# A change to a kernel

A Trainium2 kernel in Tile. Each change is traced through the code before it is run; then its result is given, and at the end why.

## The inputs

From the reference program:

~~~python
D_MODEL = 1024
BATCH = 1
SEQ = 1024
DEPTH = 1
GLA_HEADS = 4
GLA_DK = D_MODEL // 2
GLA_DV = D_MODEL
GLA_HK = GLA_DK // GLA_HEADS
GLA_HV = GLA_DV // GLA_HEADS
GLA_RANK = 16
GLA_TAU = 16.0
GLA_CHUNK = 64
SB_HEADS = 8
SB_WIDTH = D_MODEL
SB_HD = SB_WIDTH // SB_HEADS
SB_BLOCK = 128
N_BRANCH = 2
EPS = 1e-6
SPLIT_SIZES = [GLA_DK, GLA_DK, GLA_DV, GLA_DV, GLA_RANK,
               SB_WIDTH, SB_WIDTH, SB_WIDTH, SB_WIDTH, N_BRANCH * D_MODEL]
SPLIT_IDX = [int(v) for v in np.cumsum(SPLIT_SIZES)[:-1]]
IN_COLS = int(sum(SPLIT_SIZES))
kernel_name = "gla_stickbreaking_gated_hybrid"
_drawn_inputs = setup_inputs
def setup_inputs(seed: int = 0) -> dict:
    key = jax.random.key(seed)
    ks = jax.random.split(key, 12)
    f = jnp.float32
    x = jax.random.normal(ks[0], (BATCH, SEQ, D_MODEL), f)
    norm_g = 1.0 + 0.02 * jax.random.normal(ks[1], (D_MODEL,), f)
    w_in = jax.random.normal(ks[2], (D_MODEL, IN_COLS), f) * D_MODEL ** -0.5
    w_dec_up = jax.random.normal(ks[3], (GLA_RANK, GLA_DK), f) * GLA_RANK ** -0.5
    b_dec = 0.1 * jax.random.normal(ks[4], (GLA_DK,), f)
    gla_norm_g = 1.0 + 0.02 * jax.random.normal(ks[5], (GLA_HV,), f)
    w_pa = jax.random.normal(ks[6], (GLA_DV, D_MODEL), f) * GLA_DV ** -0.5
    w_pb = jax.random.normal(ks[7], (SB_WIDTH, D_MODEL), f) * SB_WIDTH ** -0.5
    b_gate = 0.01 * jax.random.normal(ks[8], (N_BRANCH * D_MODEL,), f)
    w_o = jax.random.normal(ks[9], (D_MODEL, D_MODEL), f) * D_MODEL ** -0.5
    final_g = 1.0 + 0.02 * jax.random.normal(ks[10], (D_MODEL,), f)
    return {"x": x, "norm_g": norm_g, "w_in": w_in, "w_dec_up": w_dec_up, "b_dec": b_dec,
            "gla_norm_g": gla_norm_g, "w_pa": w_pa, "w_pb": w_pb, "b_gate": b_gate,
            "w_o": w_o, "final_g": final_g}
def setup_inputs(seed=0):
    import zlib
    import numpy as np
    out = dict(_drawn_inputs(seed))
    spreads = {}
    factors = {'norm_g': 3.724, 'b_dec': 4.247, 'gla_norm_g': 23.771, 'b_gate': 27.805, 'final_g': 8.518}
    for name, (base, spread) in spreads.items():
        noise = np.random.default_rng([zlib.crc32(name.encode()), seed]).standard_normal(out[name].shape)
        drawn = base * np.exp(spread * noise) if base else spread * noise
        out[name] = __import__('jax').numpy.asarray(drawn.astype(out[name].dtype))
    for name, factor in factors.items():
        out[name] = (out[name] * factor).astype(out[name].dtype)
    return out
~~~

## The kernel

This version passes the check below. Parts that the changes do not touch are left out, as marked.

~~~python
import math
from contextlib import ExitStack
import concourse.bass as bass
import concourse.tile as tile
from concourse import mybir
from concourse._compat import with_exitstack
from concourse.masks import make_identity
F32 = mybir.dt.float32
F32R = mybir.dt.float32r
AF = mybir.ActivationFunctionType
ALU = mybir.AluOpType
PSUM = bass.MemoryType.PSUM
P = 128
T = 1024
D = 1024
KB = D // P
NT = T // P
HALF = 512
EPS = 1e-6
GLA_H = 4
SB_H = 8
DV = 256
# ... lines 23 to 25 left out
RANK = 16
C_GQ, C_GK, C_GV, C_GG, C_GR = 0, 512, 1024, 2048, 3072
C_SQ, C_SK, C_SV, C_SG, C_MA, C_MB = 3088, 4112, 5136, 6160, 7184, 8208
SB_PLAN = [0, 0, 0, 1, 0, 0, 1, 0]
BANKS = {"pp": 3, "z": 2}
WARM = (13, 4)
GLA_AT = 63
EDGE = 224
SCRATCH = 1024
class Line:
    def __init__(self, items):
        self.items = list(items)
    def run(self, n=None):
        while self.items and (n is None or n > 0 or not self.items[0][1]):
            f, unit = self.items.pop(0)
            f()
            if unit and n is not None:
                n -= 1
class Pairs:
    def __init__(self, jobs, late):
# ... lines 46 to 55 stand in the diff
            nxt = self.jobs[i + 1] if i + 1 < len(self.jobs) else None
            if u == 0:
                self.jobs[i]["split"][3]()
            elif nxt and u in (2, 4, 6):
                nxt["split"][u // 2 - 1]()
            if u == 1 and i + 2 < len(self.jobs):
                self.jobs[i + 2]["load"]()
            due = self.late.pop(0) if self.late else None
            self.jobs[i]["unit"](u)
            if due:
                due()
            self.at += 1
            if n is not None:
                n -= 1
@with_exitstack
def hybrid_layer(ctx: ExitStack, tc: tile.TileContext, x, norm_g, w_in, w_up, b_dec,
                 gla_g, w_pa, w_pb, b_gate, w_o, final_g, out):
    nc = tc.nc
# ... lines 74 to 76 left out
    edge = ctx.enter_context(tc.tile_pool(name="edge", bufs=1, side="right"))
    edge.tile([P, EDGE // 4], F32, tag="edge", name="edge")
    const = ctx.enter_context(tc.tile_pool(name="const", bufs=1))
    dram = ctx.enter_context(tc.tile_pool(name="dram", bufs=1, space=bass.MemoryType.DRAM))
    ps = ctx.enter_context(tc.tile_pool(name="ps", bufs=2, space=PSUM))
    sw = ctx.enter_context(tc.tile_pool(name="sw", bufs=3, reuse_waits="tile"))
    ev = ctx.enter_context(tc.tile_pool(name="ev", bufs=5, reuse_waits="tile"))
    hp = ctx.enter_context(tc.tile_pool(name="hp", bufs=1, side="right", reuse_waits="tile"))
    def dram_set(nm, count, shape, dt=F32):
        return [dram.tile(shape, dt, tag=f"{nm}{i}", name=f"d_{nm}{i}") for i in range(count)]
    d_q, d_k = (dram_set(nm, SB_H, [P, 2, T]) for nm in "qk")
    d_v = dram_set("v", SB_H, [P, NT, 2, P])
    d_sg = dram_set("sg", SB_H, [P, T])
    d_osb = dram_set("osb", SB_H, [P, T])
    d_gq, d_gk, d_e1, d_e2 = (dram_set(nm, GLA_H, [P, T]) for nm in ("gq", "gk", "e1", "e2"))
    d_gv = dram_set("gv", GLA_H, [P, NT, 2, DV])
    d_gg = dram_set("gg", GLA_H, [P, 2, T])
    d_ogl = dram_set("ogl", 2, [P, 2, GLA_H, T])
    d_ga, d_gb, d_ma = (dram_set(nm, KB, [P, T]) for nm in ("ga", "gb", "ma"))
    d_a21 = dram_set("a21", 2, [P, 4, HALF])
    d_t = dram_set("t", 8, [P, 4, HALF])
    d_s = {nm: dram_set("s" + nm, 2, [P, 2, HALF]) for nm in ("S3", "A22")}
    ident = const.tile([P, P], F32, tag="ident", name="ident")
    make_identity(nc, ident)
    warm = ps.tile([P, HALF], F32, tag="av", name="warm", bufs=1)
    def keep_warm(n):
        for _ in range(n):
# ... lines 104 to 108 left out
    def load_cols(vrow):
# ... lines 110 to 112 left out
        pt = ps.tile([P, HALF], F32, tag="tr", name="vcol_ps")
        nc.tensor.transpose(pt[:, 0:22], vrow, ident[0:22, 0:22])
        nc.vector.tensor_copy(vcol, pt[:, 0:22])
    def split(src, hi, lo, eng=nc.vector):
        nc.scalar.activation(hi, src, AF.Copy)
        eng.tensor_sub(lo, src, hi.bitcast(F32))
    def half(n):
        return slice(n * HALF, (n + 1) * HALF)
    def raw_tile():
        return sw.tile([P, KB, DV], F32, tag="raw", name="raw", bufs=2)
    def w_tile(s):
        return sw.tile([P, KB, P], F32R, tag="w" + s, name="w" + s)
    def load_w(w, c0, eng=nc.vector, raw=None):
        raw = raw_tile()[:, :, 0:P] if raw is None else raw
        nc.sync.dma_start(raw, w[:, c0:c0 + P].rearrange("(k p) c -> p k c", p=P))
        hi, lo = w_tile("h"), w_tile("l")
        split(raw, hi, lo, eng)
        return hi, lo
    def load_w256(w, c0):
        raw = raw_tile()
        nc.sync.dma_start(raw, w[:, c0:c0 + DV].rearrange("(k p) c -> p k c", p=P))
        res = []
        for i in range(2):
            hi, lo = (w_tile(s).rearrange("p k c -> p (k c)").rearrange("p (k c) -> p k c", c=DV) for s in "hl")
            split(raw[:, 4 * i:4 * i + 4], hi, lo)
            res.append((hi, lo))
        return res
    def proj_t(w, quads, n, tag="pp"):
        whi, wlo = w
        pt = ps.tile([P, HALF], F32, tag=tag, name=tag, bufs=BANKS[tag])
# ... lines 143 to 149 left out
    def proj_n(ws, quads, tb, n=DV, early=False):
        pt = ps.tile([P, HALF], F32, tag="pp", name="pp", bufs=3)
        cs = slice(tb % 4 * P, (tb % 4 + 1) * P)
        ops = {}
        for kb in range(KB):
            q = quads[tb // 4, kb % 2]
            h_, l_ = q[0][:, kb // 2, cs], q[1][:, kb // 2, cs]
            whi, wlo = ws(kb)
            ops[kb] = (h_, whi), (h_, wlo), (l_, whi)
        order = ([(kb, i) for half_ in ((0, 2, 1, 3), (4, 6, 5, 7)) for i in (0, 2, 1) for kb in half_] if early else
                 [(kb, i) for kb in range(KB) for i in range(3)])
        for k, (kb, i) in enumerate(order):
            nc.tensor.matmul(pt[:, 0:n], *ops[kb][i], start=k == 0, stop=k == 3 * KB - 1)
        return pt[:, 0:n]
    def rows_of(ws):
        return lambda kb: (ws[kb // 4][0][:, kb % 4], ws[kb // 4][1][:, kb % 4])
    def rstd_of(ssq, inv_n, r):
        nc.vector.tensor_scalar(r, ssq, inv_n, EPS, op0=ALU.mult, op1=ALU.add)
        nc.gpsimd.tensor_tensor(r, r, nhalf, op=ALU.pow)
    def pair_job(w, c0, evict, before=None):
        t = {}
        def load():
            raw = raw_tile()
            nc.sync.dma_start(raw, w[:, c0:c0 + DV].rearrange("(k p) c -> p k c", p=P))
            b = raw.rearrange("p (j two) (e c) -> p two e j c", two=2, c=P)
            tt = sw.tile([P, 4, 4, P], F32, tag="tt", name="tt", bufs=1)
            t2, t1, t3, t4 = (tt[:, i] for i in range(4))
# ... lines 177 to 180 left out
            t["b"], t["tt"] = b, tt
        def two(nm, src):
            hi, lo = (w_tile(s).rearrange("p k c -> p (k c)").rearrange("p (e j c) -> p e j c", e=2, c=P)
                      for s in "hl")
            split(src, hi, lo)
            for e in range(2):
                t[nm[e]] = (hi[:, e], lo[:, e])
        def b22():
            hi, lo = (sw.tile([P, 4, P], F32R, tag="d" + s, name="d" + s, bufs=1) for s in "hl")
            split(t["b"][:, 1, 1], hi, lo)
            t["B22"] = hi, lo
        splits = [lambda: two(("B11", "B21"), t["b"][:, :, 0]), lambda: two(("T2", "T1"), t["tt"][:, 0:2]),
                  b22, lambda: two(("T3", "T4"), t["tt"][:, 2:4])]
        def product(bank, b, a, first=False):
            if first:
                t[bank] = ps.tile([P, HALF], F32, tag="pp", name="pp", bufs=3)
            pt, (bh, bl), (ah, al) = t[bank], t[b], comb[a]
            for j in range(4):
                nc.tensor.matmul(pt, bh[:, j], ah[:, j], start=first and j == 0, stop=False, skip_group_check=True)
                nc.tensor.matmul(pt, bh[:, j], al[:, j], start=False, stop=False, skip_group_check=True)
                nc.tensor.matmul(pt, bl[:, j], ah[:, j], start=False, stop=j == 3, skip_group_check=True)
        def keep(nm, bank):
            t[nm] = ev.tile([P, HALF], F32, tag="f", name="f")
            nc.scalar.activation(t[nm], t[bank], AF.Copy)
        def unit(u):
            if before:
                before(u)
            if u == 0:
                product("x", "B11", "A11", first=True)
                keep("s1", "x")
            elif u == 1:
                product("y", "B21", "A12", first=True)
                evict(0, 0, t["y"], t["s1"])
            elif u == 2:
                product("x", "T2", "S2")
                keep("s2", "x")
            elif u == 3:
                product("z", "T1", "S1", first=True)
                keep("s5", "z")
            elif u == 4:
                product("x", "T3", "S3")
                evict(1, 1, t["x"], t["s5"])
            elif u == 5:
                product("z", "B22", "S4")
                evict(1, 0, t["z"], t["s2"])
            else:
                product("x", "T4", "A22")
                evict(0, 1, t["x"], None)
        return lambda: {"load": load, "split": splits, "unit": unit}
    def total(bank, add):
        if add is None:
            return bank
        nc.vector.tensor_add(add, bank, add)
        return add
    def stage():
        return ev.tile([P, 2, HALF], F32R, tag="o", name="o", bufs=3)
    def quarter(pool, nm, tag):
        return tuple(pool.tile([P, 4, HALF], F32R, tag=tag + s, name=nm + s, bufs=1) for s in "hl")
    SIDE = {(0, 0): "a11", (0, 1): "a12", (1, 1): "a22"}
    def quads_in(last_pool, nm):
        q = {k: quarter(hp, nm + tag, tag) for k, tag in SIDE.items()}
        q[1, 0] = quarter(last_pool, nm + "a21", "a21")
        return q
    a21b = ctx.enter_context(tc.tile_pool(name="a21b", bufs=1, side="right", reuse_waits="tile"))
    s_ctx = ExitStack()
    sp = s_ctx.enter_context(tc.tile_pool(name="sp", bufs=1, side="right", reuse_waits="tile"))
    SLOTS = ["a21h", "a21l", "s1h", "s1l", "s3h", "s3l", "s4h", "s4l"]
    def slot(i, shape, name, dt=F32):
        n = math.prod(shape[1:])
        return ((a21b if i < 2 else sp).tile([P, 4, HALF], dt, tag=SLOTS[i], name=name, bufs=1)
                .rearrange("p a b -> p (a b)")[0:shape[0], 0:n])
    a21_ctx = ExitStack()
    a21p = a21_ctx.enter_context(tc.tile_pool(name="a21p", bufs=1, side="right", reuse_waits="tile"))
    hq = quads_in(a21p, "h")
    comb = {"A11": hq[0, 0], "A12": hq[0, 1], "A22": hq[1, 1]}
    rcode = const.tile([P, NT, RANK], F32, tag="rcode", name="rcode")
    VR = DV + RANK
    vst = {}
    vend = const.tile([P, SB_H, NT], F32, tag="vend", name="vend")
    def store_v(key, i, tb):
        if tb % 2:
            nc.sync.dma_start(d_gv[i][:, tb - 1:tb + 1], vst.pop((key, tb // 2)).bitcast(F32))
    def v_stage(key, tb):
        if tb % 2 == 0:
# ... lines 265 to 283 stand in the diff
            nc.sync.dma_start(raw[:, :, DV:VR], rows[:, C_GR:C_GR + RANK].rearrange("(k p) c -> p k c", p=P))
            return raw, hi, lo
        xss, rs = {}, {}
        def norm_a(tb):
            ssq = p0.tile([P, 1], F32, tag="ssq", name="ssq")
            xs = xss[tb] = p0.tile([P, D], F32, tag="xs", name="xs")
            nc.scalar.activation(xs, xts[tb], AF.Square, accum_out=ssq)
            r = rs[tb] = p0.tile([P, 1], F32, tag="r", name="r")
            rstd_of(ssq, 1.0 / D, r)
        def by_parity(a):
            return a.rearrange("p (j two c) -> p two j c", two=2, c=P)
        def norm_b(tb, g=None):
            out_, in_, gain = ((xss[tb], xts[tb], gb) if g is None else
                               (by_parity(a)[:, g] for a in (xss[tb], xts[tb], gb)))
            nc.vector.scalar_tensor_tensor(out_, in_, rs[tb], gain, op0=ALU.mult, op1=ALU.mult)
        ws0 = [load_vr(0)]
        load_x(1)
# ... lines 301 to 306 stand in the diff
            split(pt[:, 0:DV], st[:, 0], st[:, 1])
            store_v(0, 0, tb)
            nc.vector.tensor_copy(rcode[:, tb], pt[:, DV:VR])
        def turn_x(tb, gs=(0, 1)):
            xs = by_parity(xss[tb])
            for g in gs:
                pt = ps.tile([P, HALF], F32, tag="tr", name="tr")
                for j in range(4):
                    nc.tensor.transpose(pt[:, j * P:(j + 1) * P], xs[:, g, j], ident)
                cs = slice(tb % 4 * P, (tb % 4 + 1) * P)
                q = hq[tb // 4, g]
                split(pt.rearrange("p (a b) -> p a b", a=4), q[0][:, :, cs], q[1][:, :, cs])
        with tc.manual_schedule(engines={mybir.EngineType.Activation, mybir.EngineType.DVE}):
            norm_a(0)
            (raw0, hi0, lo0), (raw1, hi1, lo1) = ws0
            norm_b(0, 0)
            norm_b(0, 1)
            xs = by_parity(xss[0])
            pts = []
            for g in range(2):
                pt = ps.tile([P, HALF], F32, tag="tr", name="tr")
                for j in range(4):
                    nc.tensor.transpose(pt[:, j * P:(j + 1) * P], xs[:, g, j], ident)
                pts.append(pt.rearrange("p (a b) -> p a b", a=4))
                nc.scalar.activation(hq[0, g][0][:, :, 0:P], pts[g], AF.Copy)
            nc.vector.tensor_copy(hi0, raw0)
            keep_warm(WARM[1])
            for g in range(2):
                nc.vector.tensor_sub(hq[0, g][1][:, :, 0:P], pts[g], hq[0, g][0][:, :, 0:P].bitcast(F32))
            norm_a(1)
            nc.vector.tensor_sub(lo0, raw0, hi0.bitcast(F32))
            nc.scalar.activation(hi1, raw1, AF.Copy)
            norm_b(1, 0)
            nc.vector.tensor_sub(lo1, raw1, hi1.bitcast(F32))
            norm_b(1, 1)
            ws0 = [w[1:] for w in ws0]
            for tb in range(1, NT):
                if tb + 1 < NT:
                    norm_a(tb + 1)
                turn_x(tb)
# ... lines 347 to 420 stand in the diff
            o = stage()
            split(v, o[:, 0], o[:, 1])
            nc.sync.dma_start(dst[2 * i + J][:, :, half(n)], o.bitcast(F32))
        return pair_job(w_in, c0 + i * DV, evict)
    def gqk_pair(c0, i, scale, d_e, dst):
        es = {}
        def before(u):
            if u in (0, 3, 4, 5):
                J, n = {0: (0, 0), 3: (1, 1), 4: (1, 0), 5: (0, 1)}[u]
                es[J, n] = ev.tile([P, HALF], F32, tag="f", name="f")
                nc.sync.dma_start(es[J, n], d_e[2 * i + J][:, half(n)])
        def evict(J, n, bank, add):
            h, e = 2 * i + J, es.pop((J, n))
            nc.vector.scalar_tensor_tensor(e, total(bank, add), scale, e, op0=ALU.mult, op1=ALU.mult)
            nc.sync.dma_start(dst[h][:, half(n)], e)
        return pair_job(w_in, c0 + i * DV, evict, before)
    def silu(v, dst):
        o = stage().bitcast(F32)
        nc.scalar.activation(o[:, 0], v, AF.Sigmoid)
        nc.vector.tensor_mul(o[:, 1], v, o[:, 0])
        nc.sync.dma_start(dst, o[:, 1])
    def gg_pair(h):
        return pair_job(w_in, C_GG + h * DV,
                        lambda J, n, bank, add: silu(total(bank, add), d_gg[h][:, J, half(n)]))
    def merge_pair(c0, i, dst):
        def evict(J, n, bank, add):
            if add is None:
                add = ev.tile([P, HALF], F32, tag="f", name="f")
                nc.scalar.activation(add, bank, AF.Copy)
            else:
                total(bank, add)
            nc.sync.dma_start(dst[2 * i + J][:, half(n)], add)
        return pair_job(w_in, c0 + i * DV, evict)
    def merge_gate(o, src, b0, eb, n):
        nc.sync.dma_start(o, src[eb][:, half(n)])
        nc.scalar.activation(o, o, AF.Sigmoid, bias=vcol[:, b0 + eb:b0 + eb + 1])
    def sg_pair(i):
        return pair_job(w_in, C_SG + i * DV,
                        lambda J, n, bank, add: silu(total(bank, add), d_sg[2 * i + J][:, half(n)]))
    def sv_pair(i):
        held = []
        def evict(J, n, bank, add):
            if add is None:
                add = ev.tile([P, HALF], F32, tag="f", name="f")
                nc.scalar.activation(add, bank, AF.Copy)
            else:
                total(bank, add)
            h = 2 * i + J
            nc.vector.tensor_copy(vend[:, h, 4 * n:4 * n + 4], add[:, P - 1:HALF:P])
            held.append((J, n, h, add))
# ... lines 471 to 473 left out
        def diff(J, n, h, add):
            d = ev.tile([P, HALF], F32, tag="f", name="f")
            nc.vector.tensor_sub(d[:, 1:HALF], add[:, 0:HALF - 1], add[:, 1:HALF])
            if n:
                nc.vector.tensor_sub(d[:, 0:1], vend[:, h, 3:4], add[:, 0:1])
            else:
                nc.vector.tensor_scalar(d[:, 0:1], add[:, 0:1], -1.0, None, op0=ALU.mult)
            def turn():
                pt = ps.tile([P, HALF], F32, tag="tr", name="tr")
                for b in range(4):
                    nc.tensor.transpose(pt[:, b * P:(b + 1) * P], d[:, b * P:(b + 1) * P], ident)
                o = stage()
                split(pt, o[:, 0], o[:, 1])
                for e in range(2):
                    nc.sync.dma_start(d_v[h][:, 4 * n:4 * n + 4, e],
                                      o[:, e].bitcast(F32).rearrange("p (b c) -> p b c", c=P))
            late.append(turn)
# ... lines 491 to 505 stand in the diff
    nc.sync.dma_start(wup, w_up)
    wst = dq.tile([P, GLA_H * P], F32R, tag="wst", name="wst")
    rst = dq.tile([P, T], F32R, tag="rst", name="rst")
    rmask = dq.tile([P, T], F32, tag="rmask", name="rmask")
    nc.gpsimd.memset(wst.bitcast(F32), 0.0)
    nc.gpsimd.memset(rst.bitcast(F32), 0.0)
    nc.gpsimd.memset(rmask, 1.0)
    nc.gpsimd.memset(ch3(rmask)[:, :, 0:1], 0.0)
    U, E = {}, {}
    def stack(dst, src, rows):
        for r0, part in zip((0, 32, 64), rows):
            if part == "h":
                nc.scalar.activation(dst[r0:r0 + RANK], src, AF.Copy)
        r0 = 32 * rows.index("l")
        nc.vector.tensor_sub(dst[r0:r0 + RANK], src, dst[0:RANK].bitcast(F32))
    def code(n):
        if n == 0:
            stack(wst, wup, "hlh")
        pt = ps.tile([P, HALF], F32, tag="tr", name="tr")
# ... lines 525 to 527 left out
    def logit(h):
        U[h], E[h] = (dq.tile([P, T], F32, tag=t, name=t, bufs=2) for t in "ue")
        for n in range(2):
            pt = ps.tile([P, HALF], F32, tag="tr", name="tr")
            nc.tensor.matmul(pt, wst[:, h * P:(h + 1) * P], rst[:, half(n)], start=True, stop=True)
            nc.vector.tensor_scalar(U[h][:, half(n)], pt, vcol[:, 16 + h:17 + h], None, op0=ALU.add)
# ... lines 534 to 539 left out
    def decay_d(h):
        nc.vector.scalar_tensor_tensor(E[h], U[h], 0.0, E[h], op0=ALU.min, op1=ALU.subtract)
    def decay_e(h):
        nc.vector.tensor_tensor_scan(U[h], rmask, E[h], 0.0, op0=ALU.mult, op1=ALU.add)
# ... lines 544 to 555 left out
    manual = ExitStack()
    manual.enter_context(tc.manual_schedule(engines={mybir.EngineType.Activation, mybir.EngineType.DVE}))
    for jobs in djobs:
        for fn, h in jobs:
            fn(h)
        pairs.run(1)
    dq_ctx.close()
    wt = {}
    tq_ctx = ExitStack()
    tq = tq_ctx.enter_context(tc.tile_pool(name="tq", bufs=4, reuse_waits="tile"))
    def t_load(k, two):
        if two == 0:
            wt[k] = tq.tile([P, 4, HALF], F32, tag="t", name="t")
        rows = slice((2 * (k % 4) + two) * P, (2 * (k % 4) + two + 1) * P)
        if k < 4:
            for e in range(2):
                nc.sync.dma_start(wt[k][:, 2 * two + e].rearrange("p (i c) -> p i c", c=P),
                                  w_pb[rows].rearrange("p (i e c) -> p e i c", e=2, c=P)[:, e])
        else:
            nc.sync.dma_start(wt[k][:, 2 * two:2 * two + 2], w_o[rows].rearrange("p (h c) -> p h c", h=2))
    def t_sum(k, i):
        dst, x1, x2_ = ((0, 1, 0), (1, 3, 1), (3, 3, 0), (2, 2, 3))[i]
        nc.vector.tensor_sub(wt[k][:, dst], wt[k][:, x1], wt[k][:, x2_])
    def t_store(k, i):
        nc.sync.dma_start(d_t[k][:, 2 * i:2 * i + 2], wt[k][:, 2 * i:2 * i + 2])
    tjobs = [[] for _ in range(GLA_AT - len(djobs))]
    for k in range(8):
        at = 4 * k
        for i in range(2):
            tjobs[at + i].append((t_load, (k, i)))
            tjobs[at + 9 + i].append((t_store, (k, i)))
        for i in range(4):
            tjobs[at + 6 + i // 2].append((t_sum, (k, i)))
    for jobs in tjobs:
        pairs.run(1)
        for fn, args in jobs:
            fn(*args)
    manual.close()
    tq_ctx.close()
    gl_ctx = ExitStack()
    gv = gl_ctx.enter_context(tc.tile_pool(name="gv", bufs=2, reuse_waits="tile"))
# ... lines 597 to 604 left out
    steps = [(h, b) for h in range(GLA_H) for b in range(NT)]
    def split2(src, shape, tag, bufs=2):
        hi = gv.tile(shape, F32R, tag=tag + "h", name=tag + "h", bufs=bufs)
        lo = gv.tile(shape, F32R, tag=tag + "l", name=tag + "l", bufs=bufs)
        split(src, hi, lo)
        return hi, lo
    def gl_head(h):
        ends = ebl[:, h].rearrange("p (b two) -> p b two", two=2)
        fac = gv.tile([P, 3, NT, 2], F32, tag="fac", name="fac")
# ... lines 614 to 619 left out
    def gl_half(h, m):
# ... lines 621 to 625 left out
        nc.gpsimd.tensor_mul(ch3(q2), ch3(qe),
                             gh[h]["fac"][:, 1, 4 * m:4 * m + 4].rearrange("p b two -> p (b two)")
                             .unsqueeze(2).to_broadcast([P, 8, CH]))
        ghalf[h, m] = {"qe": qe, "q2": q2, "ke": ke}
    def gl_load(h, b):
        v = gv.tile([P, 2, DV], F32R, tag="v", name="v", bufs=3)
        nc.sync.dma_start(v.bitcast(F32), d_gv[h][:, b])
# ... lines 633 to 635 left out
    def gl_local(h, b):
        t, q, fac = gblk[h, b], ghalf[h, b // 4], gh[h]["fac"]
        c = b % 4 * P
        ts = slice(c, c + P)
        a = am[b % 2]
        pa = ps.tile([P, HALF], F32, tag="z", name="pa")
        nc.tensor.matmul(pa[0:CH, 0:P], q["ke"][:, c:c + CH], q["q2"][:, ts], start=True, stop=True)
# ... lines 643 to 647 left out
        if b:
            t["qs"] = split2(q["q2"][:, ts], [P, P], "qs")
        if b + 1 < NT:
            k2 = gv.tile([P, 2, CH], F32, tag="k2", name="k2", bufs=1)
            nc.vector.tensor_mul(k2, ch3(q["ke"][:, ts]),
                                 fac[:, 0, b].unsqueeze(2).to_broadcast([P, 2, CH]))
            pt = ps.tile([P, HALF], F32, tag="tr", name="tr")
            nc.tensor.transpose(pt[:, 0:P], k2.rearrange("p two t -> p (two t)"), ident)
            t["kn"] = split2(pt[:, 0:P], [P, P], "kn")
    def mm3(dst, a, b, start=True, stop=True):
        nc.tensor.matmul(dst, a[0], b[0], start=start, stop=False)
        nc.tensor.matmul(dst, a[0], b[1], start=False, stop=False)
        nc.tensor.matmul(dst, a[1], b[0], start=False, stop=stop)
    def gl_out(h, b):
        t, st_ = gblk[h, b], gh[h]
        if b + 1 < NT:
            pu = ps.tile([P, HALF], F32, tag="z", name="pu")
            mm3(pu[:, 0:DV], t["kn"], t["v"])
        po = ps.tile([P, HALF], F32, tag="av", name="po", bufs=1)
        mm3(po[:, 0:DV], t["am"], t["v"], stop=b == 0)
        if b:
            mm3(po[:, 0:DV], t["qs"], st_["Ss"], start=False)
        if b == 0:
            S = st_["S"] = gv.tile([P, DV], F32, tag="S", name="S", bufs=1)
            nc.vector.tensor_copy(S, pu[:, 0:DV])
        elif b + 1 < NT:
            S = st_["S"]
            nc.vector.scalar_tensor_tensor(S, S, st_["fac"][:, 2, b, 0:1], pu[:, 0:DV],
                                           op0=ALU.mult, op1=ALU.add)
        if b + 1 < NT:
            st_["Ss"] = split2(S, [P, DV], "Ss", 1)
        on = t["on"] = gv.tile([P, DV], F32, tag="on", name="on", bufs=1)
        ssq = gv.tile([P, 1], F32, tag="ssq", name="ssq")
        nc.scalar.activation(on, po[:, 0:DV], AF.Square, accum_out=ssq)
        r = gv.tile([P, 1], F32, tag="r", name="r")
        rstd_of(ssq, 1.0 / DV, r)
        nc.vector.tensor_scalar(on, po[:, 0:DV], r, None, op0=ALU.mult)
    def gl_gate(h, b):
        t = gblk.pop((h, b))
        pt = ps.tile([P, HALF], F32, tag="tr", name="tr")
        for j in range(2):
            js = slice(j * P, (j + 1) * P)
            nc.tensor.transpose(pt[:, js], t["on"][:, js], ident)
        for j in range(2):
            js = slice(j * P, (j + 1) * P)
            nc.vector.scalar_tensor_tensor(t["g"][:, j], pt[:, js], vcol[:, 20 + j:21 + j], t["g"][:, j],
                                           op0=ALU.mult, op1=ALU.mult)
        o = stage()[:, :, 0:DV].rearrange("p s (e c) -> p s e c", e=2)
        split(t["g"], o[:, 0], o[:, 1])
# ... lines 697 to 700 left out
    pairs.run(4)
    gl_load(*steps[1])
    gl_local(*steps[0])
    pairs.run(2)
    for s, (h, b) in enumerate(steps):
# ... lines 706 to 712 left out
        pairs.run(4)
# ... lines 714 to 716 left out
    pairs.run(3)
    gl_gate(*steps[-1])
    gl_ctx.close()
    sl_ctx, sr_ctx = ExitStack(), ExitStack()
    sl = sl_ctx.enter_context(tc.tile_pool(name="sl", bufs=2, reuse_waits="tile"))
    qts, kts, vts = {}, {}, {}
    def load_head(h):
        kts[h] = sl.tile([P, 2, T], F32R, tag="k", name="k")
        nc.sync.dma_start(kts[h].bitcast(F32), d_k[h])
        vts[h] = [sl.tile([P, NT // 2, 2, P], F32R, tag="v", name="v", bufs=3) for _ in range(2)]
        for i, v in enumerate(vts[h]):
            nc.sync.dma_start(v.bitcast(F32), d_v[h][:, 4 * i:4 * i + 4])
    def load_q(h, m):
        if m < 2:
            t = sw.tile([P, 4, P], F32R, tag="d" + "hl"[m], name="q", bufs=1).rearrange("p a c -> p (a c)")
# ... lines 732 to 734 left out
        nc.sync.dma_start(t.bitcast(F32), d_q[h][:, :, m * DV:(m + 1) * DV])
        for e in range(2):
            qts[h, 2 * m + e] = t[:, :, e * P:(e + 1) * P]
    steps = [(h, i) for h in range(SB_H) for i in range(NT)]
    pairs.run(7 * len(pairs.jobs) - 4 - pairs.at)
    hq[1, 0] = quarter(a21b, "ha21", "a21")
    for i in range(2):
        nc.sync.dma_start(hq[1, 0][i].bitcast(F32), d_a21[i])
    load_head(0)
    pairs.run()
    for m in range(3):
        load_q(0, m)
    s_ctx.close()
    sb = sr_ctx.enter_context(tc.tile_pool(name="sb", bufs=2, side="right", reuse_waits="tile"))
# ... lines 749 to 753 left out
    wraw = raw_tile()
    near = [(sw.tile([P, 4 * HALF], F32R, tag="tt", name="ath", bufs=1),
             sw.tile([P, 4 * HALF], F32R, tag="raw", name="atl", bufs=2)),
            tuple(sb.tile([P, 13 * P], F32R, tag="at" + s, name="at" + s, bufs=1) for s in "hl")]
    near = [[a[:, 0:13 * P].rearrange("p (b c) -> p b c", c=P) for a in pair] for pair in near]
    far = [sb.tile([P, 4, HALF], F32R, tag="af" + s, name="af" + s, bufs=1) for s in "hl"]
# ... lines 760 to 762 left out
    def scores(h, i):
# ... lines 764 to 766 left out
        om = bets[h, i] = sb.tile([P, T], F32, tag="be", name="be", bufs=4)
        npc = 1 if L <= HALF else 2
        w = L // npc
        for pc in reversed(range(npc)):
            zt = ps.tile([P, HALF], F32, tag="z", name="z")
            n = max(w, 2 * P)
            ksl = slice(pc * w, pc * w + n)
# ... lines 774 to 779 left out
    def turn(h, i):
        be = bets.pop((h, i))
        g, q = divmod(i, 4)
        L = (i + 1) * P
        def go(tag, keys, dst):
            pt = ps.tile([P, HALF], F32, tag=tag, name=tag, bufs=BANKS.get(tag, 2))
            for b, k in enumerate(keys):
                c = T - L + k * P
                nc.tensor.transpose(pt[:, b * P:(b + 1) * P], be[:, c:c + P], ident)
            split(pt[:, 0:len(keys) * P].rearrange("p (a b) -> p a b", a=len(keys)), *dst)
        go("tr", range(4 * g, i + 1), [a[:, q:4 * q + 1:3] for a in near[g]])
        if g:
            go("pp", range(4), [a[:, :, q * P:(q + 1) * P] for a in far])
    def values(h, g):
# ... lines 794 to 796 left out
        pav = ps.tile([P, HALF], F32, tag="av", name="av", bufs=1)
        ops = [(k, pav, far[0][:, k], far[1][:, k]) for k in range(4)] if g else []
# ... lines 799 to 802 left out
        for s, (k, out_, ah, al) in enumerate(ops):
            vh, vl = (v[k // 4][:, k % 4, e] for e in range(2))
            first, last = s == 0, s == len(ops) - 1
# ... lines 806 to 814 left out
    def reload_dma(srcs, key, ns=(0, 1)):
        raw = raws[key] = raw_tile().rearrange("p a b -> p (a b)")[:, 0:2 * len(ns) * HALF].rearrange(
            "p (e t) -> p e t", e=2)
        for e, s in enumerate(srcs):
            nc.sync.dma_start(raw[:, e], s[:, ns[0] * HALF:(ns[-1] + 1) * HALF])
    def reload_split(quads, key, j, ns=(0, 1)):
        raw = raws.pop(key)
# ... lines 822 to 827 left out
    def load(w, c0, key):
        def go():
            raw = wk.pop(0) if wk else None
            ws[key] = load_w(w, c0, raw=raw)
            if raw is not None:
                wk.append(raw)
# ... lines 834 to 850 left out
    def o_dma(n):
        def go():
            for e in range(2):
                nm = f"a{n + 1}{e + 1}"
                oq[n, e] = quarter(a21b if nm == "a21" else hp, "o" + nm, nm)
                for i in range(2):
                    nc.sync.dma_start(oq[n, e][i].bitcast(F32), d_ogl[e][:, i, :, half(n)])
        return (go, False)
    line = [gate_load(6), gate_load(7), gate(6, 0), gate(7, 0), o_dma(0), gate(6, 1), pa_load(0), gate(7, 1), o_dma(1),
# ... lines 860 to 863 left out
    st = Line(line)
# ... lines 865 to 887 left out
    px = ctx.enter_context(tc.tile_pool(name="px", bufs=1, side="right", reuse_waits="tile"))
    pq = ctx.enter_context(tc.tile_pool(name="pq", bufs=1, reuse_waits="tile"))
# ... lines 890 to 892 left out
    mo = mo_ctx.enter_context(tc.tile_pool(name="mo", bufs=1, reuse_waits="tile"))
# ... lines 894 to 912 left out
    def sums(pre, js, nms, eng):
        for j in js:
            for nm in nms:
                x1, x2_, fn, where = {"S1": ("A21", "A22", ALU.add, None), "S3": ("A11", "A21", ALU.subtract, "A21"),
                                      "S2": ("S1", "A11", ALU.subtract, "A11" if pre else "A22"),
                                      "S4": ("A12", "S2", ALU.subtract, "A12")}[nm]
                dst = oraw[pre + where, j] if where else mo_tile("A22" if pre == "" else "N", j)
                eng.tensor_tensor(dst, oraw[pre + x1, j], oraw[pre + x2_, j], op=fn)
                oraw[pre + nm, j] = dst
    def o_load(nm, tag="raw"):
        raw = (raw_tile().rearrange("p k c -> p (k c)") if tag == "raw" else
               sw.tile([P, 4, 4, P], F32, tag="tt", name="tt", bufs=1).rearrange("p q a c -> p (q a c)"))
# ... lines 925 to 929 left out
        elif core in WQ:
# ... lines 931 to 941 left out
    def o_ends(nm, js):
        if nm not in op:
            op[nm] = (in_w() if nm == "bT3" else quarter(po[0], "wT4", "ad") if nm == "T4" else
                      place(PLACES[nm], nm))
        if isinstance(js, int):
            src = oraw[nm, js] if (nm, js) in oraw else oraw[nm][:, js]
            return (*(a[:, js] for a in op[nm]), src)
        i = js[0]
        hi, lo = op[nm][i] if isinstance(op[nm], list) else (a[:, 2 * i:2 * i + 2] for a in op[nm])
        return hi, lo, oraw[nm][:, 2 * i:2 * i + 2]
    def o_hi(nm, js):
        hi, _, src = o_ends(nm, js)
        nc.scalar.activation(hi, src, AF.Copy)
    def o_lo(nm, js):
        hi, lo, src = o_ends(nm, js)
# ... lines 957 to 992 left out
    def a_product(u, i):
        a, b_ = (op["b" + nm] for nm in PRODUCTS[u])
        first = u in (0, 1, 3)
        if u in (1, 3):
            za[i] = (ps.tile([P, HALF], F32, tag="av", name="za", bufs=1) if u == 3 and i == 3 else
                     ps.tile([P, HALF], F32, tag="pp", name="pp", bufs=3))
        bank = za[i] if u in (1, 3, 5) else xa[i]
# ... lines 1000 to 1004 left out
    OUT = {1: (0, 0, "A11", "A11"), 4: (1, 1, "A22", "N"), 5: (1, 0, "A12", "A12"), 6: (0, 1, "A21", "A21")}
# ... lines 1006 to 1024 left out
    def a_merge(u, i):
        if u not in OUT:
            return
        _, _, nm, where = OUT[u]
        o = gates.pop((u, i))
        bank = xa[i] if u in (4, 6) else za[i]
        if u != 6:
            t = kept["z", i] if u == 4 else kept[i]
            nc.vector.tensor_add(t, bank, t)
            bank = t
# ... lines 1035 to 1040 left out
    py = []
# ... lines 1042 to 1052 left out
        for J in range(2):
# ... lines 1054 to 1072 left out
        for nm, js in parts.get(k, []):
            o_hi(nm, js)
    def los(k):
        for nm, js in parts.get(k, []):
# ... lines 1077 to 1084 left out
    manual = ExitStack()
    manual.enter_context(tc.manual_schedule(engines={mybir.EngineType.Activation, mybir.EngineType.DVE,
                                                     mybir.EngineType.PE}))
# ... lines 1088 to 1109 left out
    def fresh_bank():
        return ps.tile([P, HALF], F32, tag="pp", name="pp", bufs=3)
    def add(n, t, J, bank):
# ... lines 1113 to 1115 left out
        junk = ps.tile([P, HALF], F32, tag="av", name="junk", bufs=1)
# ... lines 1117 to 1134 left out
        n, J = WHERE[u]
        add(n, t, J, zb.pop(t) if u in (1, 4) else zb[t] if u == 3 else xb[t])
# ... lines 1137 to 1153 left out
    def item(u, t):
        if u in (1, 3):
            zb[t] = fresh_bank()
        bank = zb[t] if u in (1, 3, 4) else xb[t]
# ... lines 1158 to 1163 left out
    for k, it in enumerate(items):
# ... lines 1165 to 1178 left out
        if k == 13:
            mo_ctx.close()
            po.append(ctx.enter_context(tc.tile_pool(name="po", bufs=1, side="right", reuse_waits="tile")))
            py.append(ctx.enter_context(tc.tile_pool(name="py", bufs=1, reuse_waits="tile")))
# ... lines 1183 to 1188 left out
def kernel(**inputs):
# ... lines 1190 to 1193 left out
    arrays, args = {}, []
    for name in _INS:
        a = np.ascontiguousarray(inputs[name])
        arrays[f"in_{name}_dram"] = a
        args.append(nc.dram_tensor(f"in_{name}_dram", a.shape, mybir.dt.from_np(a.dtype),
                                   kind="ExternalInput").ap())
    args.append(nc.dram_tensor("out_0_dram", (1, T, D), F32, kind="ExternalOutput").ap())
# ... lines 1201 to 1204 left out
~~~

## The check

Each version is built for the chip and then run in the instruction-level simulator with its race detector on. The run must end, and the outputs must be finite and agree with the reference within bounds. A version can fail by a data race, a semaphore race, a deadlock, NaN or inf, wrong values, a read of memory that it has not written, or a refusal by the build. The simulator fills memory that was never written with NaN and refuses most reads of bytes that still belong to an earlier tile. Tile gives a tile its slot at its first write; tiles of one tag take their slots in the order in which the code first writes them, while other ready work may be reordered; a deadlock over slots is found when the kernel is built.

## Change 1, to the kernel above

~~~diff
--- before.py
+++ after.py
@@ -46,10 +46,7 @@
         self.jobs = [j() for j in jobs]
         self.late = late
         self.at = 0
-        for j in self.jobs[:2]:
-            j["load"]()
-        for s in range(3):
-            self.jobs[0]["split"][s]()
+        self.first = [j["load"] for j in self.jobs[:2]] + self.jobs[0]["split"][:3]
     def run(self, n=None):
         while self.at < 7 * len(self.jobs) and (n is None or n > 0):
             i, u = divmod(self.at, 7)
@@ -265,19 +262,49 @@
             vst[key, tb // 2] = (stage().rearrange("p a b -> p (a b)")
                                  .rearrange("p (t s c) -> p t s c", t=2, s=2))
         return vst[key, tb // 2][:, tb % 2]
+    VH = 3 * DV // 2
+    VPRODUCTS = [("A11", "B11"), ("A12", "B21"), ("A22", "T4"), ("S1", "T1"), ("S2", "T2"), ("S4", "B22"), ("S3", "T3")]
+    vq, vsp = {}, {}
+    def vq_tile(nm):
+        if nm == "B11":
+            t = sw.tile([P, 4, 4, P], F32, tag="tt", name="vq", bufs=1).rearrange("p a b c -> p (a b c)")
+        elif nm in ("B22", "T2", "s5", "p7"):
+            return vw.tile([P, 4, VH], F32, tag="s5" if nm == "T2" else nm, name=nm)
+        else:
+            t = raw_tile().rearrange("p k c -> p (k c)")
+        return t[:, 0:4 * VH].rearrange("p (j c) -> p j c", c=VH)
+    def vq_load(nm):
+        vq[nm] = vq_tile(nm)
+        c0 = C_GV + DV + (nm[2] == "2") * VH
+        nc.sync.dma_start(vq[nm], w_in[:, c0:c0 + VH].rearrange("(j two p) c -> two p j c", two=2, p=P)[nm[1] == "2"])
+    def vq_split(u, jp):
+        src = vq[VPRODUCTS[u][1]][:, 2 * jp:2 * jp + 2]
+        hi, lo = (w_tile(s).rearrange("p k c -> p (k c)")[:, 0:2 * VH].rearrange("p (j c) -> p j c", c=VH) for s in "hl")
+        split(src, hi, lo)
+        vsp[u, jp] = hi, lo
+    def vq_sum(nm):
+        x1, x2_, where = {"T1": ("B12", "B11", "B11"), "T2": ("B22", "T1", None), "T4": ("B21", "T2", "B21"),
+                          "T3": ("B22", "B12", "B12")}[nm]
+        dst = vq[where] if where else vq_tile(nm)
+        nc.vector.tensor_sub(dst, vq[x1], vq[x2_])
+        vq[nm] = dst
+    def whole(dst, q, j):
+        nc.gpsimd.tensor_add(dst, q[0][:, j].bitcast(F32), q[1][:, j].bitcast(F32))
+    VW_AT = {4: (0, 0), 5: (0, 1), 6: (1, 0)}
+    w11 = None
     with tc.tile_pool(name="p0", bufs=3, reuse_waits="tile") as p0:
         gb = p0.tile([P, D], F32, tag="gb", name="gb", bufs=1)
         xts, xpair = {}, {}
         def load_x(tb):
             if tb % 2 == 0:
-                xpair[tb // 2] = slot(tb // 2, [P, 2 * D], "xt")
+                xpair[tb // 2] = slot((4, 5, 2, 3)[tb // 2], [P, 2 * D], "xt")
             xts[tb] = xpair[tb // 2][:, tb % 2 * D:(tb % 2 + 1) * D]
             nc.sync.dma_start(xts[tb], x2[tb * P:(tb + 1) * P, :])
         load_x(0)
         nc.sync.dma_start(gb, norm_g.partition_broadcast(P))
         def load_vr(i):
             raw = raw_tile().rearrange("p a b -> p (a b)")[:, 0:4 * VR].rearrange("p (k c) -> p k c", c=VR)
-            hi, lo = (slot(4 + 2 * i + s, [P, 4 * VR], "vw", F32R).rearrange("p (k c) -> p k c", c=VR)
+            hi, lo = (slot((6, 0)[i] + s, [P, 4 * VR], "vw", F32R).rearrange("p (k c) -> p k c", c=VR)
                       for s in range(2))
             rows = w_in[4 * i * P:(4 * i + 4) * P, :]
             nc.sync.dma_start(raw[:, :, 0:DV], rows[:, C_GV:C_GV + DV].rearrange("(k p) c -> p k c", p=P))
@@ -301,6 +328,8 @@
         ws0.append(load_vr(1))
         for tb in range(2, NT):
             load_x(tb)
+        for nm in ("B11", "B21", "B12"):
+            vq_load(nm)
         def first_v(tb):
             pt = proj_n(rows_of(ws0), hq, tb, VR, early=tb == 0)
             st = v_stage(0, tb)
@@ -347,74 +376,22 @@
                 if tb + 1 < NT:
                     norm_b(tb + 1)
                 first_v(tb - 1)
+                if tb >= 4:
+                    if tb == 4:
+                        w11 = slot(4, [P, 4 * HALF], "w11").rearrange("p (j t) -> p j t", j=4)
+                    whole(w11[:, tb - 4], hq[0, 0], tb - 4)
+                if tb in VW_AT:
+                    vq_split(*VW_AT[tb])
             first_v(NT - 1)
         load_cols(p0.tile([22, P], F32, tag="vrow", name="vrow", bufs=1))
     v_ctx = ExitStack()
-    vw = v_ctx.enter_context(tc.tile_pool(name="vw", bufs=2, reuse_waits="tile"))
-    vws, vraw = {}, {}
-    def v_load(c0, key):
-        vraw[key] = raw_tile()
-        nc.sync.dma_start(vraw[key], w_in[:, c0:c0 + DV].rearrange("(k p) c -> p k c", p=P))
-    def v_split(key, i):
-        hi, lo = ((vw.tile([P, 4, DV], F32R, tag="v" + s, name="v" + s) if i else
-                   w_tile(s).rearrange("p k c -> p (k c)").rearrange("p (k c) -> p k c", c=DV)) for s in "hl")
-        split(vraw[key][:, 4 * i:4 * i + 4], hi, lo)
-        vws.setdefault(key, []).append((hi, lo))
-    def v_unit(i, tb):
-        st = v_stage(i, tb)
-        split(proj_n(rows_of(vws[i]), hq, tb), st[:, 0], st[:, 1])
-        store_v(i, i, tb)
+    vw = v_ctx.enter_context(tc.tile_pool(name="vw", bufs=1, reuse_waits="tile"))
     def ch3(a):
         return a.rearrange("p (c t) -> p c t", t=CH)
     ebl = const.tile([P, GLA_H, NCH], F32, tag="ebl", name="ebl")
-    vjobs = [(i, C_GV + i * DV) for i in range(1, GLA_H)]
-    v_load(vjobs[0][1], vjobs[0][0])
-    v_load(vjobs[1][1], vjobs[1][0])
-    vline = []
-    for i, (key, _) in enumerate(vjobs):
-        for tb in range(NT):
-            vline.append((lambda key=key, tb=tb: v_unit(key, tb), True))
-            if tb in (3, 4) and i + 1 < len(vjobs):
-                vline.append((lambda key=vjobs[i + 1][0], a=tb - 3: v_split(key, a), False))
-            if tb == 5 and i + 2 < len(vjobs):
-                vline.append((lambda job=vjobs[i + 2]: v_load(job[1], job[0]), False))
-    st = Line(vline)
-    f = {}
-    def fresh(nm):
-        f[nm] = ev.tile([P, HALF], F32, tag="f", name="f")
-        return f[nm]
-    def whole(nm, q, j):
-        return lambda: nc.gpsimd.tensor_add(fresh(nm), q[0][:, j].bitcast(F32), q[1][:, j].bitcast(F32))
-    def sum2(nm, a, b, op=ALU.subtract):
-        return lambda: nc.gpsimd.tensor_tensor(fresh(nm), f[a], f[b], op=op)
-    def part(nm, j):
-        def go():
-            if nm not in comb:
-                comb[nm] = quarter(a21b, nm, "a21") if nm == "S2" else quarter(sp, nm, nm.lower())
-            split(f[nm], comb[nm][0][:, j], comb[nm][1][:, j])
-        return go
-    line = [[] for _ in range(25)]
-    for j in range(4):
-        ops = [whole("a21", hq[1, 0], j), whole("a22", hq[1, 1], j), sum2("S1", "a21", "a22", ALU.add),
-               whole("a11", hq[0, 0], j), sum2("S3", "a11", "a21"), sum2("S2", "S1", "a11"),
-               whole("a12", hq[0, 1], j), sum2("S4", "a12", "S2")]
-        at = [(8 * j + i) * 22 // 32 for i in range(8)]
-        for i, op in enumerate(ops):
-            line[at[i]].append(op)
-        for i, nm in ((2, "S1"), (4, "S3"), (5, "S2"), (7, "S4")):
-            line[at[i] + 2].insert(0, part(nm, j))
-    manual = ExitStack()
-    manual.enter_context(tc.manual_schedule(engines={mybir.EngineType.Activation, mybir.EngineType.DVE}))
-    for a in range(2):
-        v_split(vjobs[0][0], a)
-    st.run(1)
+    vq_load("B22")
     for i, s in enumerate("hl"):
         nc.sync.dma_start(d_a21[i], hq[1, 0][i].bitcast(F32))
-    for ops in line:
-        for op in ops:
-            op()
-        st.run(1)
-    manual.close()
     def qk_pair(c0, i, dst):
         def evict(J, n, bank, add):
             v = total(bank, add)
@@ -491,15 +468,120 @@
         return pair_job(w_in, C_SV + i * DV, evict)
     def gla_qk(i):
         return [gqk_pair(C_GQ, i, inv_sqrt, d_e1, d_gq), gqk_pair(C_GK, i, 1.0, d_e2, d_gk)]
-    st.run()
-    v_ctx.close()
-    a21_ctx.close()
     late = []
     pairs = Pairs([merge_pair(C_MA, i, d_ga) for i in range(3)] +
                   gla_qk(0) + [gg_pair(0), gg_pair(1)] + gla_qk(1) + [gg_pair(2), gg_pair(3)] +
                   [f for i in range(4) for f in (qk_pair(C_SQ, i, d_q), qk_pair(C_SK, i, d_k))] +
                   [sg_pair(i) for i in range(3)] + [merge_pair(C_MB, i, d_gb) for i in range(4)] +
                   [sv_pair(i) for i in range(4)] + [merge_pair(C_MA, 3, d_ga)], late)
+    def four(i, nm):
+        return slot(i, [P, 4 * HALF], nm).rearrange("p (j t) -> p j t", j=4)
+    w1, w12, x21 = four(7, "w1"), four(5, "w12"), {}
+    s1 = four(6, "s1")
+    def h_sum(nm, j):
+        if nm == "S1":
+            a22, x21[j] = (ev.tile([P, HALF], F32, tag="f", name="f") for _ in range(2))
+            whole(a22, hq[1, 1], j)
+            whole(x21[j], hq[1, 0], j)
+            nc.gpsimd.tensor_add(w1[:, j], x21[j], a22)
+        elif nm == "S3":
+            nc.gpsimd.tensor_sub(x21[j], w11[:, j], x21[j])
+        elif nm == "S2":
+            nc.gpsimd.tensor_sub(w11[:, j], w1[:, j], w11[:, j])
+        else:
+            whole(w12[:, j], hq[0, 1], j)
+            nc.gpsimd.tensor_sub(w12[:, j], w12[:, j], w11[:, j])
+    def h_split(nm, j):
+        if nm not in comb:
+            comb[nm] = quarter(a21b, nm, "a21") if nm == "S2" else quarter(sp, nm, nm.lower())
+        src = {"S1": lambda: w1[:, j], "S2": lambda: w11[:, j], "S3": lambda: x21[j], "S4": lambda: w12[:, j]}[nm]()
+        split(src, comb[nm][0][:, j], comb[nm][1][:, j])
+    def v_put(n, J, t, c):
+        o = stage()[:, :, 0:VH]
+        split(c, o[:, 0], o[:, 1])
+        tb = 4 * n + t
+        for h, c0, o0, w in (((1, 0, 0, DV), (2, 0, DV, P)) if J == 0 else ((2, P, 0, P), (3, 0, P, DV))):
+            nc.sync.dma_start(d_gv[h][:, tb, :, c0:c0 + w], o[:, :, o0:o0 + w].bitcast(F32))
+    vx = [ps.tile([P, HALF], F32, tag=tag, name="vx")[:, 0:VH] for tag in ("z", "z", "tr", "tr")]
+    vy, keep4 = {}, {}
+    def v_bank(u, t):
+        if u in (0, 4, 6):
+            return vx[t]
+        if u != 5:
+            vy[t] = (ps.tile([P, HALF], F32, tag="av", name="vy", bufs=1) if t == 3 else
+                     ps.tile([P, HALF], F32, tag="pp", name="pp", bufs=3))[:, 0:VH]
+        return vy[t]
+    def v_item(u, jp, t, bank):
+        (ah, al), (bh, bl) = comb[VPRODUCTS[u][0]], vsp[u, jp]
+        ts = slice(t * P, (t + 1) * P)
+        for i in range(2):
+            j = 2 * jp + i
+            nc.tensor.matmul(bank, ah[:, j, ts], bh[:, i], start=u < 4 and j == 0, stop=False, skip_group_check=True)
+            nc.tensor.matmul(bank, ah[:, j, ts], bl[:, i], start=False, stop=False, skip_group_check=True)
+            nc.tensor.matmul(bank, al[:, j, ts], bh[:, i], start=False, stop=j == 3, skip_group_check=True)
+    def v_evict(u, t):
+        if u == 0:
+            nc.scalar.activation(s1[:, t, 0:VH], vx[t], AF.Copy)
+        elif u == 1:
+            nc.vector.tensor_add(s1[:, t, 0:VH], vy[t], s1[:, t, 0:VH])
+            v_put(0, 0, t, s1[:, t, 0:VH])
+        elif u in (2, 3):
+            nm = ("p7", "s5")[u - 2]
+            if t == 0:
+                keep4[nm] = vq_tile(nm)
+            nc.scalar.activation(keep4[nm][:, t], vy[t], AF.Copy)
+        elif u == 5:
+            c = sw.tile([P, 4, P], F32, tag="d" + "hl"[t % 2], name="c", bufs=1).rearrange("p a c -> p (a c)")[:, 0:VH]
+            nc.scalar.activation(c, vy[t], AF.Copy)
+            nc.vector.tensor_add(c, vx[t], c)
+            v_put(0, 1, t, c)
+        elif u == 6:
+            for J, nm in ((1, "s5"), (0, "p7")):
+                c = keep4[nm][:, t]
+                nc.vector.tensor_add(c, vx[t], c)
+                v_put(1, J, t, c)
+    due = {k: [] for k in range(60)}
+    def at(k, fn, *args):
+        due[k].append((fn, args))
+    for k, nm in ((0, "T1"), (2, "T2"), (6, "T4"), (14, "T3")):
+        at(k, vq_sum, nm)
+    at(5, vq_split, 1, 1)
+    for u in range(2, 7):
+        at(8 * u - 7, vq_split, u, 0)
+        at(8 * u - 4 if u == 4 else 8 * u - 3, vq_split, u, 1)
+    for nm, ks in (("S1", (16, 18, 20, 22)), ("S2", (26, 28, 31, 33)), ("S4", (34, 36, 39, 41)), ("S3", (42, 44, 46, 47))):
+        for j in range(4):
+            at(ks[j], h_split, nm, j)
+    for u in range(7):
+        if u != 4:
+            for t in range(4):
+                due[8 * u + 5 + t].insert(0, (v_evict, (u, t)))
+    for k, fn in zip((40, 46, 49, 53, 55), pairs.first):
+        at(k, fn)
+    manual = ExitStack()
+    manual.enter_context(tc.manual_schedule(engines={mybir.EngineType.Activation, mybir.EngineType.DVE,
+                                                     mybir.EngineType.PE}))
+    for j in range(4):
+        h_sum("S1", j)
+    for j in range(4):
+        h_sum("S3", j)
+        h_sum("S2", j)
+    for j in range(4):
+        h_sum("S4", j)
+    for k in range(60):
+        if k < 56:
+            u, r = divmod(k, 8)
+            jp, t = divmod(r, 4)
+            if jp == 0:
+                bank = v_bank(u, t)
+            else:
+                bank = vx[t] if u in (0, 4, 6) else vy[t]
+            v_item(u, jp, t, bank)
+        for fn, args in due[k]:
+            fn(*args)
+    manual.close()
+    v_ctx.close()
+    a21_ctx.close()
     dq_ctx = ExitStack()
     dq = dq_ctx.enter_context(tc.tile_pool(name="dq", bufs=1, reuse_waits="tile"))
     wup = dq.tile([RANK, GLA_H * P], F32, tag="wup", name="wup")
~~~

### Trace

1. Hunks.
- `Pairs.__init__`: two loads and three splits are deferred into `self.first` (tags raw, tt, wh/wl, dh/dl).
- New `vq_*` helpers: weight quarters [P,4,384] in tt, raw and vw (B22, s5, p7); `whole` on GpSimd.
- x pairs move to slots 4,5,2,3; `vw` hi/lo move to 6,7 and 0,1.
- B11, B21 and B12 are loaded early.
- Token loop: `w11` in slot 4, three `vq_split`. The old V units and sum line go; vw becomes bufs=1.
- A 60-step schedule, manual on ACT/DVE/PE: slots 5,6,7, tag f, PSUM z,z,tr,tr,pp×3,av, stores to `d_gv[1..3]`.

2. Does the algebra give C?
- `hq[n,g]` is token half n, k-parity g. `(j two p)` indexed by `nm[1]` gives k-block 2j+two, matching `q[:, kb // 2]`.
- S1=A21+A22, S3=A11−A21, S2=S1−A11, S4=A12−S2. T1=B12−B11, T2=B22−T1, T3=B22−B12, T4=B21−T2.
- u0: vx=A11B11, copied to s1. u1: C11=s1+A12B21.
- u2: p7=A22T4. u3: vy=S1T1, copied to s5. u4: vx+=S2T2.
- u5: vy+=S4B22, and C12=vx+vy. u6: vx+=S3T3, C22=vx+s5, C21=vx+p7.
- Test of C21, the A21 terms: T2+(−T3)=B22−B12+B11−B22+B12=B11. A22 terms: T2+T4=B21. A11 terms: B11−T2+T3=0. Correct.

3. `v_put` columns. J=0 covers V columns 256..639: head 1 takes o 0:256, head 2 columns 0:128 take o 256:384. J=1 covers 640..1023: head 2 columns 128:256, then head 3. With `tb = 4 * n + t` all 8 blocks of heads 1–3 are written once.

4. Do the in-place sums destroy a value still needed?
- T1 overwrites B11 at k=0; B11 was split at tb=4,5.
- T4 overwrites B21 at k=6; its splits ran at tb=6 and k=5.
- T3 overwrites B12 at k=14; T1 read it at k=0.
- `h_sum("S3", j)` reads `w11[:, j]` before `h_sum("S2", j)` overwrites it, and S4 then reads S2 there.
- `whole(w11...)` starts at tb=4, after `turn_x(3)` completed `hq[0,0]`.
Every overwrite follows its last reader in trace order, and Tile tracks these edges.

5. wh/wl, 3 slots. Split (u,jp) is read at k=8u+4jp..+3.
- (1,1) at k=5 needs (0,0), done at 3.
- (2,0) at 9 needs (0,1), done at 7.
- (4,1) at 28 needs (3,0), done at 27; `due[28]` runs after that item.
- (6,1) at 45 needs (5,0), done at 43.
- Pair split 0 at 49 needs (5,1), done at 47. Split 1 at 53 needs (6,0), done at 51.
Each split is also traced before its first use: (u,0) at 8u−7, (u,1) no later than 8u−3.

6. raw (2), tt (1), dh/dl, s5.
- B21 and B12 wait for raw0/raw1, freed by `lo0` and `lo1` early in the first manual block.
- Job 0's load at k=40 takes B21's slot (last read k=13) and tt (T1 last read k=21).
- Job 1's load at k=46 takes B12's slot, last read at k=45.
- Job 1's tt waits for job 0's `split[3]` in the later `pairs.run`. Could this block manual DVE order? The writing lines 177–180 are left out. `run` already issues load i+2 at u=1, inside a manual ACT/DVE block, while job i+1's tt still has readers at u=4. A writer on ACT or DVE would block there, so the writer is on neither.
- `c` uses dh,dl,dh,dl at k=45..48, each read at once; b22 follows at k=55.
- The s5 copy first writes at k=29, after T2's last split at k=28.

7. The eight big slots.
- Slot 4: x pair 0 (last read `norm_b(1)`), w11 (last reads: S2 split k=33, S4 sums), S3 hi at k=42.
- Slot 5: w12's last read is at k=41; S3 lo is written at k=42.
- Slot 6: vr0 hi until `first_v(7)`, s1 from k=5 to 16, S4 hi at k=34.
- Slot 7: w1 last split at k=22; S4 lo at k=34.
- Slots 0,1: S2 at k=26. Slots 2,3: S1 at k=16.
- First uses: S1 at 24; S2 j0,1 at 32 (split 26,28), j2,3 at 36 (31,33); S4 at 40 (34,36) and 44 (39,41); S3 at 48 (42..47).
No write precedes the release that it needs.

8. Tag f, 5 slots. The order is a22₀, x21₀, … a22₃, x21₃. The four x21 live until k=42..47, and each a22 dies at its add. The peak is 4+1=5. Tile takes a slot from the free pool, so a22₃ reuses a freed a22 slot. No `v_evict` branch takes f before k=47.

9. PSUM. z2+tr2+pp3+av1 = 8 banks, one group per bank.
- `start=u < 4 and j == 0` starts vx at u0 and fresh vy at u1–3. u4–6 accumulate.
- The Trainium skill, PSUM — Partial Sum Buffer, states that only TensorE changes the written-bits and that they stay set until the next first matmul in that bank. No other start touches these banks, so the reads in between do no harm.
- Evictions at 8u+5+t precede the reallocation at 8(u+1)+t: pp at 13→16, av at 16→19. `vy[3]` is still the old tile at k=16.
- u5's read of vx[0] (k=45) precedes u6's write (48); vx[3] is read at 48 and written at 51.
- The same page allows VectorE one PSUM tensor input. u5 copies vy to `c` on ACT first; u1 and u6 use one. All GpSimd operands are in SBUF.

10. SBUF bytes per partition while vw is open.
- sw: 16384+24576+8192+4096 = 53248.
- ev: 10240+12288 = 22528.
- hp 49152, a21b 16384, sp 49152, a21p 16384.
- vw: 3×6144 = 18432 (before: 16384).
- Sum 225280. Printed small tiles: edge 224, ident 512, rcode 512, vend 256, ebl 256 (taking NCH=16), vcol about 96. Total 227136.
- The limit is roughly 229376 less the scratch. A 16 KiB scratch could not hold the passing 223232, so `SCRATCH = 1024` is taken as the reserve: about 228,200.
- About 1,100 bytes remain for const tiles in left-out lines, such as `nhalf`. The printed lines fit.

11. Removed block. Its waits guarded `comb` and `d_gv`; both are now written by `h_split` and `v_put`, before `pairs.run` and `gl_load` in trace order. `v_ctx` and `a21_ctx` still close before dq opens. `[nm[1] == "2"]` indexes with a bool, which is a Python int; the Trainium skill does not say more.

12. Weighing. No fault is certain. The possible ones, in the order met: the space margin of about 1,100 bytes at build, then the full f tag. The riskiest new access is the s5 copy into T2's slot, closed by `at(8 * u - 4 if u == 4 ...)` placing T2's last split at k=28. The version is expected to pass.

Verdict before the run: it passes the check (chance of passing: 70 in 100).

### Result

The version passed the check. It also gave the right result on a Trainium2 chip.

## Why change 1 passed

A near version deadlocked:

~~~text
DeadlockException: Deadlock detected!
Tile tr_1346 (needed by I-1347, InstMatmult from kernel.py::608) is waiting for a slot of tag 'tr' (without tag= or offset=, a tile's tag is its name) of pool 'ps' (bufs=2); all of that tag's slots are held by vx_705, vx_706.
Tile raw_1187 (needed by I-1188, InstDMACopy from kernel.py::170) is waiting for a slot of tag 'raw' (without tag= or offset=, a tile's tag is its name) of pool 'sw' (bufs=2); all of that tag's slots are held by raw_1110, raw_252.
Tile ha21h_7559 (needed by I-7561, InstDMACopy from kernel.py::824) is waiting for a slot of tag 'a21h' of pool 'a21b' (bufs=1); all of that tag's slots are held by S2h_990.
[cut]
~~~

From that version to this one:

~~~diff
--- before.py
+++ after.py
@@ -549,5 +549,5 @@
     for u in range(2, 7):
         at(8 * u - 7, vq_split, u, 0)
-        at(8 * u - 3, vq_split, u, 1)
+        at(8 * u - 4 if u == 4 else 8 * u - 3, vq_split, u, 1)
     for nm, ks in (("S1", (16, 18, 20, 22)), ("S2", (26, 28, 31, 33)), ("S4", (34, 36, 39, 41)), ("S3", (42, 44, 46, 47))):
         for j in range(4):
~~~

The tightest spot is tag `s5` in `vw` (`bufs=1`). `tag="s5" if nm == "T2" else nm` makes T2 and the kept S1·T1 product share one slot.

The rule comes from the code and the message's wording. A tile takes its slot at its first write and waits until the holder's last reader has finished, and `manual_schedule` fixes ACT order.

`v_evict(3, 0)` goes to the front of `due[29]` (8·3+5+0), and its ACT copy is the first write of `s5`. T2's last reader is `vq_split(4, 1)`.

The near version had `8 * u - 3` = 29, so that split's ACT copy stood behind the `s5` copy. The copy waited for the slot, and the slot waited for the split. The build deadlocked and gave no program. `8 * u - 4 if u == 4` moves the split to 28, where the wh/wl slots of (3,0), last read at 27, are free.

The printed part of the message does not name `s5`, so its lines are likely downstream waits:
- `vx_705` and `vx_706` hold `tr` until the u=6 evictions.
- `raw_252` is likely B12/T3, read until k=45.
- `S2h_990`, first written at k=26, is read from k=32.

All three fit a stall at 29. The right result on the chip comes from the separate chip run.

The trace in hindsight. Steps 6 and 12 decided it: "The s5 copy first writes at k=29, after T2's last split at k=28" rests on the one code line in which the deadlocked version differs. Step 5 showed that 28 is safe for wh/wl.

Four points rested on left-out lines or a guess:
- Step 6 inferred the engine that writes `tt`.
- Step 8 assumed slots come from a free pool.
- Step 10 guessed NCH=16, the size of `vcol` and `SCRATCH` as the reserve.
- Step 11 left the bool index open.

The pass settles that the space fits, five `f` slots suffice, job 1's early load blocks nothing and the index works. It does not confirm the margin of about 1,100 bytes.

To carry over. When two tiles share a one-slot tag inside a manually ordered block, check that the old tile's last reader comes before the new tile's first write in the order of their common engine. Include the order within one step, where `insert(0, ...)` puts the writer first.
